# A change to a kernel

A Trainium2 kernel in raw Bass. Each change is traced through the code before it is run; then its result is given, and at the end why.

## The inputs

From the reference program:

~~~python
D_MODEL = 1024
BATCH = 1
SEQ = 1024
DEPTH = 2
GRID_W = 64
CTX_LEN = 256
HEAD_DIM = 64
ROPE_THETA = 10000.0
NORM_EPS = 1e-6
Q_BLOCK = 128
MIX_WIDTH = D_MODEL
A_HEADS = (MIX_WIDTH // 2) // (2 * HEAD_DIM)
A_QK = A_HEADS * 2 * HEAD_DIM
A_VDIM = 2 * HEAD_DIM
A_WIDTH = A_HEADS * A_VDIM
B_HEADS = (MIX_WIDTH // 2) // HEAD_DIM
B_WIDTH = B_HEADS * HEAD_DIM
NA_ROWS = 8
NA_COLS = 16
EVEN_IN = 2 * A_QK + A_WIDTH + 3 * B_WIDTH
C_HEADS = (MIX_WIDTH // 2) // HEAD_DIM
C_KV_HEADS = 2
C_REP = C_HEADS // C_KV_HEADS
C_Q = C_HEADS * HEAD_DIM
C_KV = C_KV_HEADS * HEAD_DIM
WINDOW = 128
D_HEADDIM = 64
D_INNER = MIX_WIDTH // 2
D_HEADS = D_INNER // D_HEADDIM
D_GROUPS = 2
D_HPG = D_HEADS // D_GROUPS
D_STATE = 128
D_CONV = 5
D_XBC = D_INNER + 2 * D_GROUPS * D_STATE
SSD_CHUNK = 128
ODD_IN = C_Q + 2 * C_KV + D_XBC + D_INNER + 2 * D_HEADS
N_EXPERTS = 16
EXPERT_FF = D_MODEL
CAPACITY_FACTOR = 2
~~~

The reference program's inputs, by name, type and shape:

~~~text
x: float32 [1, 1024, 1024]
c: float32 [1, 1024]
ctx: float32 [1, 256, 1024]
c_ctx: float32 [1024]
l0_w_mod: float32 [1024, 6144]
l0_b_mod: float32 [6144]
l0_g_pre_mix: float32 [1024]
l0_g_post_mix: float32 [1024]
l0_g_pre_ffn: float32 [1024]
l0_g_post_ffn: float32 [1024]
l0_w_in: float32 [1024, 3072]
l0_w_out: float32 [1024, 1024]
l0_lam_q1: float32 [64]
l0_lam_k1: float32 [64]
l0_lam_q2: float32 [64]
l0_lam_k2: float32 [64]
l0_subln_g: float32 [128]
l0_rpb: float32 [8, 15, 31]
l0_w_router: float32 [1024, 16]
l0_w_gate: float32 [16, 1024, 1024]
l0_w_up: float32 [16, 1024, 1024]
l0_w_down: float32 [16, 1024, 1024]
l1_w_mod: float32 [1024, 6144]
l1_b_mod: float32 [6144]
l1_g_pre_mix: float32 [1024]
l1_g_post_mix: float32 [1024]
l1_g_pre_ffn: float32 [1024]
l1_g_post_ffn: float32 [1024]
l1_w_in: float32 [1024, 2320]
l1_w_out: float32 [1024, 1024]
l1_sinks: float32 [8]
l1_conv_w: float32 [5, 1, 1024]
l1_conv_b: float32 [1024]
l1_a_log_f: float32 [8]
l1_a_log_b: float32 [8]
l1_dt_bias_f: float32 [8]
l1_dt_bias_b: float32 [8]
l1_d_skip: float32 [8]
l1_gnorm_g: float32 [512]
l1_w_router: float32 [1024, 16]
l1_w_gate: float32 [16, 1024, 1024]
l1_w_up: float32 [16, 1024, 1024]
l1_w_down: float32 [16, 1024, 1024]
~~~

## The kernel

This version passes the check below. Parts that the changes do not touch are left out, as marked.

~~~python
from contextlib import ExitStack
import math
import concourse.bass as bass
from concourse import mybir
F32 = mybir.dt.float32
I32 = mybir.dt.int32
U32 = mybir.dt.uint32
ALU = mybir.AluOpType
ACT = mybir.ActivationFunctionType
AX = mybir.AxisListType
P = 128
BANK = 512
D = 1024
KD = D // P
SEQ, CTX = 1024, 256
NTX, NTC = SEQ // P, CTX // P
# ... lines 17 to 22 left out
HD = 64
START = 1
SCALE = HD ** -0.5
class Signals:
# ... lines 27 to 29 left out
    def new(self):
        self.count += 1
        return self.stack.enter_context(self.nc.semaphore(f"signal{self.count}"))
# ... lines 33 to 47 left out
class Stage:
# ... lines 49 to 53 left out
    def sb(self, name, shape, dt=F32):
        return self.stack.enter_context(self.nc.sbuf_tensor(f"{self.name}_{name}", shape, dt))
    def ps(self, name, shape, dt=F32):
        return self.stack.enter_context(self.nc.psum_tensor(f"{self.name}_{name}_ps", shape, dt))
    def sem(self, name):
        s = Stage.signals.take()
        self.sems.append(s)
        return s
    def renew(self, sp):
        Stage.signals.renew(sp)
    def pool_sem(self, K, name):
        return K.stack.enter_context(self.nc.semaphore(f"{self.name}_{name}"))
# ... lines 66 to 69 left out
class Ahead:
    def __init__(self, nc, K, name, side=None):
        self.nc, self.K, self.name, self.side, self.stack = nc, K, name, side, ExitStack()
    def __enter__(self):
        return self
    def sb(self, name, shape, dt=F32):
        return self.stack.enter_context(self.nc.sbuf_tensor(f"{self.name}_{name}", shape, dt, side=self.side))
    def sem(self, name):
        return Stage.signals.take()
# ... lines 79 to 83 left out
        self.eng, self.sem, self.before, self.base, self.n = eng, sem, 0, 0, 0
# ... lines 85 to 89 left out
        self.before, self.n, self.per = self.before + self.n, 0, per
# ... lines 91 to 109 left out
class FirstLoads(Ahead):
    SLOTS = 4
    HALF = NT // 2
# ... lines 113 to 139 left out
class RestOfModulation:
    SLOTS = 4
    def __init__(self, nc, st, K, rest, accs, name="mod", places=None, w_in=None):
# ... lines 143 to 151 left out
        self.w_in = [st.sem(f"{name}_w_in{s}") for s in range(self.slots)] if w_in is None else w_in
# ... lines 153 to 158 left out
        for a, (_, b_mod, _) in enumerate(self.rest):
# ... lines 160 to 197 left out
class AttentionAhead(Ahead):
    PREP = [(which, list(range(j, min(j + 4, NT)))) for which in range(2) for j in range(0, NT, 4)]
    def __init__(self, nc, K, proj, rope, subln_g, lam_vectors):
        super().__init__(nc, K, "attn_a_ahead", side="right")
        sb, sem = self.sb, self.sem
# ... lines 203 to 207 left out
        self.rope_in, self.const_in, self.rope_done, self.t_done, self.t_out, self.dve_step, self.pool_step = (sem(n) for n in (
# ... lines 209 to 211 left out
    def load_constants(self, eng):
# ... lines 213 to 215 left out
        for j, vec in enumerate(self.lam_vectors):
            eng.dma_start(self.lv[:, j, :], vec.rearrange("(a n) -> a n", a=1).broadcast_to([P, HD])).then_inc(self.const_in, 16)
# ... lines 218 to 230 left out
    def turn(self, pe, T, at):
        which, tiles = self.PREP[at]
        rotated, raw = ((self.qr, self.q), (self.kr, self.k))[which]
        pe.wait_ge(self.rope_done, START + 2)
        if at >= 2:
            pe.wait_ge(self.t_out, START + at - 1)
# ... lines 237 to 239 left out
    def turned(self, act, T, at):
        which, tiles = self.PREP[at]
        act.wait_ge(self.t_done, START + at + 1)
        to = (self.qT, self.kT)[which][0][:, tiles[0] * P:(tiles[-1] + 1) * P]
        self.nc.scalar.activation(to, T[at % 2][:, 0:len(tiles), :].rearrange("p a b -> p (a b)"), ACT.Copy,
                                  scale=SCALE if which == 0 else 1.0).then_inc(self.t_out, 1)
def project(nc, K, begun, following, res, mod, w_in, proj, window_bias):
    ROUNDS = w_in.shape[1] // BANK
    SLOTS, ORDER, PAIRS = FirstLoads.SLOTS, FirstLoads.ORDER, FirstLoads.HALF
    HALF, COLS = KD // 2, BANK // 2
# ... lines 250 to 253 left out
    with Stage(nc, "proj0") as st:
# ... lines 255 to 266 left out
        Z, W = st.ps("z", [P, BANK]), st.ps("w", [P, BANK])
        T = tp[0]
# ... lines 269 to 286 left out
        with nc.Block() as block:
# ... lines 288 to 320 left out
            def _(act):
# ... lines 322 to 328 left out
                def normed(i):
# ... lines 330 to 338 left out
                    nc.scalar.activation(xn[:, i % 2], xt[:, s], ACT.Copy, scale=ms[:, i:i + 1]).then_inc(xn_done, 1)
                def keep(b):
                    act.wait_ge(mm_done, START + b * STEPS + 1)
                    after(act, dve_out, 3 * b)
                    nc.scalar.activation(kept[:, 0], X[b % 2][:, left], ACT.Copy).then_inc(act_out, 1)
                    act.wait_ge(mm_done, START + b * STEPS + 2)
                    nc.scalar.activation(kept[:, 1], Z[:, left], ACT.Copy).then_inc(act_out, 1)
                    act.wait_ge(mm_done, START + b * STEPS + 3)
                    nc.scalar.activation(kept[:, 2], X[b % 2][:, left], ACT.Copy).then_inc(act_out, 1)
                def last_quarter(b):
# ... lines 349 to 352 left out
                    nc.scalar.activation(ob[:, b % 2, 1, left], X[b % 2][:, left], ACT.Copy).then_inc(act_out, 1)
# ... lines 354 to 388 left out
            def _(pe):
# ... lines 390 to 397 left out
                def step(b, n):
# ... lines 399 to 401 left out
                    if n == 0:
# ... lines 403 to 408 left out
                        to, by, at = x, [hT[:, k, a] for k in range(HALF)], [w[:, s, k, left] for k in range(HALF)]
                    elif n == 1:
# ... lines 411 to 418 left out
                        to, by, at = Z, [rows[:, 0, k, sums] for k in range(HALF)], [cols[:, s, 0, k, :] for k in range(HALF)]
                    elif n == 2:
# ... lines 421 to 423 left out
                        to, by, at = x, [rows[:, 1, k, sums] for k in range(HALF)], [cols[:, s, 1, k, :] for k in range(HALF)]
                    elif n == 3:
                        pe.wait_ge(act_out, START + 4 * b + 2)
                        to, by, at = Z, [rows[:, 2, k, sums] for k in range(HALF)], [w[:, s, HALF + k, right] for k in range(HALF)]
                    elif n == 4:
                        pe.wait_ge(act_out, START + 4 * b + 3)
                        to, by, at = x, [hT[:, k, c] for k in range(HALF)], [w[:, s, k, right] for k in range(HALF)]
                    elif n == 5:
                        after(pe, dve_out, 3 * b)
                        to, by, at = W, [hT[:, HALF + k, a] for k in range(HALF)], [w[:, s, HALF + k, left] for k in range(HALF)]
                    else:
# ... lines 435 to 437 left out
                        to, by, at = x, [hT[:, HALF + k, c] for k in range(HALF)], [cols[:, s, 2, k, :] for k in range(HALF)]
# ... lines 439 to 557 left out
class Constants:
    def __init__(self, nc, stack):
        self.stack = stack
        self.ident = stack.enter_context(nc.sbuf_tensor("ident", [P, P], F32))
# ... lines 562 to 564 left out
        with Stage(nc, "const") as st:
            filled = st.sem("filled")
            with nc.Block() as block:
                @block.gpsimd
                def _(pool):
                    nc.gpsimd.memset(self.neg_half[:], -0.5).then_inc(filled, 1)
                    nc.gpsimd.memset(self.eps[:], EPS).then_inc(filled, 1)
                    nc.gpsimd.memset(self.ident[:], 0.0).then_inc(filled, 1)
# ... lines 573 to 578 left out
    to = dst[:].rearrange("p t (n two) -> p t n two", two=2)
# ... lines 580 to 585 left out
def differential_attention(nc, K, first, following, proj, layer_idx, out, rest):
    H = 4
    V0 = 2 * BANK
    LAM_INIT = 0.8 - 0.6 * math.exp(-0.3 * layer_idx)
    ITEMS = H * NT
    AHEAD = 3
    SLOTS = 3
# ... lines 593 to 597 left out
    def rounds(t):
        first, n = (0, NT) if t < NTX else (NTX, NTC)
        return [list(range(j, min(j + 4, first + n))) for j in range(first, first + n, 4)]
    PREP = first.PREP
# ... lines 602 to 604 left out
    chunk_at, turn_at = [0], [len(PREP)]
# ... lines 606 to 608 left out
    with Stage(nc, "attn_a") as st:
# ... lines 610 to 617 left out
        aT = st.sb("aT", [P, NT, P])
# ... lines 619 to 628 left out
        S = [[st.ps(f"s{s}{m}", [P, BANK]) for m in range(2)] for s in range(2)]
        T = [st.ps(f"t{s}", [P, 4, P]) for s in range(2)]
        O = st.ps("o", [P, BANK])
        const_in, rope_done, t_done, t_out, q_in, k_in = first.const_in, first.rope_done, first.t_done, first.t_out, first.q_in, first.k_in
        (s_done, r_done, c_done, a_done, o_done, o_out, lam_sum, lam_exp, dve_step, pool_step) = (st.sem(n) for n in (
# ... lines 634 to 641 left out
        with nc.Block() as block:
            @block.sync
            def _(sp):
                def load_qk(h):
                    if h >= 2:
                        sp.wait_ge(t_done, START + turn_at[(h - 2) * NT + len(PREP) + 1])
                    first.load_qk(sp, h)
                def load_v(h):
                    if h >= 2:
                        sp.wait_ge(o_done, START + (h - 1) * NT)
# ... lines 652 to 668 left out
            def _(pool):
                link = Link(pool, pool_step)
                def rotate(h, sources):
                    s = h % 2
                    for src, dst, loaded in sources:
                        pool.wait_ge(loaded[s], START + 16 * (h // 2 + 1))
                        pool.wait_ge(t_done, START + turn_at[(h - 1) * NT] if h >= 2 else START + len(PREP))
                        rotate_pairs(nc.gpsimd, link, src[s], dst, cos, sin, t1, t2)
                        pool.sem_inc(rope_done, 1)
                def normalise(h, first=0, end=NT):
                    s, n = h % 2, end - first
                    part = ob[:, s, first:end]
                    pool.wait_ge(o_out, START + h * NT + end)
# ... lines 682 to 685 left out
                    pool.dma_start(out.rearrange("(t p) n -> p t n", p=P)[:, first:end, h * P:(h + 1) * P], part).then_inc(stored[s], 16)
# ... lines 687 to 700 left out
            def _(act):
                act.wait_ge(lam_sum, START + 1)
                nc.scalar.activation(ls[:], ls[:], ACT.Exp).then_inc(lam_exp, 1)
                def prep_out(h, which, tiles, at):
# ... lines 705 to 707 left out
                    here = T[at % 2][:, 0:len(tiles), :].rearrange("p a b -> p (a b)")
                    if h == H and which == 0 and tiles[0] < NTX:
                        to, here = following.by_block_of_queries(to), following.by_block_of_queries(here, of_rows=True)
                    nc.scalar.activation(to, here, ACT.Copy, scale=SCALE if which == 0 else 1.0).then_inc(t_out, 1)
# ... lines 712 to 718 left out
                def transposed(n, j):
                    tiles, at = rounds(n % NT)[j], turn_at[n] + j
                    act.wait_ge(t_done, START + at + 1)
                    nc.scalar.activation(aT[:, tiles[0]:tiles[-1] + 1, :], T[at % 2][:, 0:len(tiles), :], ACT.Copy).then_inc(t_out, 1)
                def output(n):
                    h, t = divmod(n, NT)
                    act.wait_ge(o_done, START + n + 1)
# ... lines 726 to 729 left out
                    nc.scalar.activation(sq[:, n % 2], O[:, 0:P], ACT.Square, scale=r[:, n % 4, 0:1],
                                         accum_out=ms[:, h % 2, t:t + 1]).then_inc(o_out, 1)
# ... lines 732 to 756 left out
            def _(dve):
# ... lines 758 to 774 left out
                def reciprocals(n):
                    for m in range(2):
                        dve.wait_ge(exp_done[m], START + n + 1)
                    if n >= 4:
                        dve.wait_ge(o_out, START + n - 3)
# ... lines 780 to 784 left out
                def combine(n):
# ... lines 786 to 788 left out
                    if n >= 2:
                        dve.wait_ge(t_done, START + turn_at[n - 2] + len(rounds((n - 2) % NT)))
# ... lines 791 to 819 left out
            def _(pe):
                def prepare(h, which, tiles, at):
# ... lines 822 to 828 left out
                    pe.wait_ge(t_out, START + at - 1)
# ... lines 830 to 832 left out
                def score(n, j):
                    h, t = divmod(n, NT)
                    i, first, (c, w) = chunk_at[n] + j, keys(t)[0], chunks(t)[j]
                    if j == 0:
                        pe.wait_ge(t_out, START + (turn_at[(h - 1) * NT + len(PREP) + 1] if h else len(PREP)))
# ... lines 838 to 840 left out
                    for m in range(2):
                        mm = nc.tensor.matmul(S[i % 2][m][:, 0:w], qT[h % 2][m * HD:(m + 1) * HD, t * P:(t + 1) * P],
                                              kT[h % 2][m * HD:(m + 1) * HD, first + c:first + c + w], start=True, stop=True)
                    mm.then_inc(s_done, 1)
                def turn_round(n, j):
                    t, at = n % NT, turn_at[n] + j
                    if j == 0:
                        pe.wait_ge(a_done, START + n + 1)
                    pe.wait_ge(t_out, START + at - 1)
                    for i, kt in enumerate(rounds(t)[j]):
                        c = kt * P - keys(t)[0]
                        mm = nc.tensor.transpose(T[at % 2][:, i, :], a[:, n % 2, c:c + P], K.ident[:])
                    mm.then_inc(t_done, 1)
                def weigh_values(n, j):
# ... lines 855 to 857 left out
                    pe.wait_ge(t_out, START + turn_at[n] + j + 1)
                    if j == 0 and n >= 1:
                        pe.wait_ge(o_out, START + n)
                    last = rounds(t)[-1][-1]
                    for kt in rounds(t)[j]:
                        mm = nc.tensor.matmul(O[:, 0:P], aT[:, kt, :], v[:, h % 2, kt, :], start=(kt * P == keys(t)[0]), stop=(kt == last))
                    if kt == last:
                        mm.then_inc(o_done, 1)
# ... lines 866 to 868 left out
                for n in range(ITEMS):
                    ahead = n + AHEAD
                    todo = [j for j in range(len(chunks(ahead % NT)))] if ahead < ITEMS else []
                    turns = len(rounds(n % NT))
# ... lines 873 to 878 left out
                    for which, tiles in prep_of(n):
                        prepare(n // NT + 1, which, tiles, turn_at[n] + turns)
# ... lines 881 to 887 left out
GRID = 64
LINE, BIASES = 96, 8 * 15
ROWS_IN, COLS_IN = 8, 16
# ... lines 891 to 895 left out
class WindowBias:
# ... lines 897 to 905 left out
    def spread(self, sp):
# ... lines 907 to 909 left out
        for h in range(8):
            last = 1 if h == 7 else 0
            sp.dma_start(table[:, h * 15 * LINE:(h + 1) * 15 * LINE + last], zeros[:, 0:15 * LINE + last]).then_inc(self.cleared, 16)
# ... lines 913 to 922 left out
        for h in range(8):
# ... lines 924 to 926 left out
            for j, c in enumerate(BIAS_BLOCKS):
# ... lines 928 to 945 left out
class NearAhead(Ahead):
# ... lines 947 to 963 left out
    def load_bias(self, eng, i, to, done):
        for half in range(2):
            for r in range(ROWS_IN):
                row = ROWS_IN * half + r
                seen = min(max(row - 4, 0), 8)
                at, rel = (seen - 4 * half) * KEY_COLS, (seen - row + 7) * KEY_COLS
# ... lines 970 to 972 left out
class BandAhead(Ahead):
# ... lines 974 to 978 left out
    def load_qk(self, sp):
        for h2 in range(2):
            sp.dma_start(self.q[:, 0:NTX, h2 * HD:(h2 + 1) * HD], self.rows[:, 0:NTX, h2 * 4 * HD:(h2 * 4 + 1) * HD]).then_inc(self.q_in, 16)
        sp.dma_start(self.k[:], self.rows[:, :, BANK:BANK + P]).then_inc(self.k_in, 16)
class MixAhead(Ahead):
# ... lines 984 to 992 left out
    def load_chunk(self, eng, k, to, done):
        if k in self.from_rows or self.from_turned[0]:
            eng.dma_start(to[:], self.w_out[k * P:(k + 1) * P, :]).then_inc(done, 16)
        else:
            for m in range(2):
                first = (m * 4 + k) * HD
                eng.dma_start(to[m * HD:(m + 1) * HD, :], self.w_out[first:first + HD, :]).then_inc(done, 16)
# ... lines 1000 to 1002 left out
def local_attention(nc, K, kind, proj, sinks=None, first=None, following=None):
    near = kind == "near"
    PAIRS = 4
    NL = 3
    W = NL * P + CTX
    NQ = NT if near else NTX
    ITEMS = PAIRS * NQ
    AHEAD = 3
    SLOTS = 4
    HEADS = 2 if near else 1
    VT = 4 * BLOCKS_ACROSS + NTC if near else NT
# ... lines 1014 to 1019 stand in the diff
        if near:
            half, c = divmod(t, BLOCKS_ACROSS)
            return 3 * half + (0, 1, 1, 2)[c]
        return {0: 0, 7: 2}.get(t, 1)
    def span(t):
# ... lines 1025 to 1033 stand in the diff
        return local + ([(ctx, SEQ + ctx - NL * P, c + w - ctx)] if c + w > ctx else [])
    def rounds(t):
# ... lines 1036 to 1043 stand in the diff
    PREP = Q_PREP + K_PREP if near else Q_PREP
    FIRST = [] if near else Q_PREP + K_PREP
    def tile(n):
        return (n + NTX) % NQ if near else n % NQ
    def prep_of(n):
        i, t = divmod(n, NQ)
        return [PREP[t - 1]] if i + 1 < PAIRS and 1 <= t <= len(PREP) else []
    chunk_at, turn_at = [0], [len(FIRST)]
    for n in range(ITEMS):
        chunk_at.append(chunk_at[n] + len(chunks(tile(n))))
        turn_at.append(turn_at[n] + len(rounds(tile(n))) + len(prep_of(n)))
    def prepared(i):
        return turn_at[(i - 1) * NQ + len(PREP) + 1] if i else len(FIRST)
    def turned_by(engine, at):
        return (at + 1 - engine) // 2
    with Stage(nc, "attn_" + kind) as st:
        v = st.sb("v", [P, BUFS, VT, P])
        if near:
            q, k = [first.q, st.sb("q", [P, NT, P])], [first.k, st.sb("k", [P, NT, P])]
            qT, kT = [first.qT, st.sb("qT", [P, ROWS])], [first.kT, st.sb("kT", [P, ROWS])]
        else:
            q, k = [first.q, st.sb("q1", [P, NT, P])], [first.k]
# ... lines 1066 to 1087 stand in the diff
        rows = proj.rearrange("(t p) n -> p t n", p=P)
        if near:
            bias_in = [first.bias_in, st.sem("bias_in")]
        else:
            sunk = st.sem("sunk")
            sink = st.sb("sink", [P, 2, PAIRS])
            nsink = st.sb("nsink", [P, 2, PAIRS])
        with nc.Block() as block:
            @block.sync
            def _(sp):
                def load_qk(i):
                    s = i % 2
                    if i >= (3 if near else 2):
                        sp.wait_ge(t_done, START + prepared(i - 2))
                    if near:
                        sp.dma_start(q[s][:], rows[:, :, Q0 + i * P:Q0 + (i + 1) * P]).then_inc(q_in[s], 16)
                        sp.dma_start(k[s][:], rows[:, :, K0 + i * P:K0 + (i + 1) * P]).then_inc(k_in[s], 16)
                    else:
                        for h2 in range(2):
                            at = Q0 + (h2 * PAIRS + i) * HD
                            sp.dma_start(q[s][:, 0:NQ, h2 * HD:(h2 + 1) * HD], rows[:, 0:NQ, at:at + HD]).then_inc(q_in[s], 16)
# ... lines 1109 to 1113 left out
                def load_v(i):
                    if i >= 2:
                        sp.wait_ge(o_done, START + (i - 1) * NQ)
# ... lines 1117 to 1123 left out
                if not near:
# ... lines 1125 to 1133 left out
                for i in range(PAIRS):
                    if i + 2 < PAIRS:
                        load_qk(i + 2)
                        if near:
# ... lines 1138 to 1143 left out
            def _(pool):
                link = Link(pool, pool_step)
                if near:
                    nc.gpsimd.memset(bias[1][:], NEG).then_inc(ready, 1)
                else:
# ... lines 1149 to 1169 left out
                    for n in range(ITEMS):
                        sink_column(n)
            def copy_turned(eng, at, to, here, scale):
                if at % 2 == 0:
                    eng.wait_ge(t_done, START + at + 1)
                    nc.scalar.activation(to, here, ACT.Copy, scale=scale).then_inc(t_out[0], 1)
                else:
                    eng.wait_ge(t_done, START + at + 1)
                    nc.vector.tensor_scalar(to, here, scale, None, ALU.mult).then_inc(t_out[1], 1)
            def prep_out(eng, i, which, tiles, at):
                to = (qT[i % 2], kT[i % BUFS])[which][:, tiles[0] * P:(tiles[-1] + 1) * P]
                here = T[at % 3][:, 0:len(tiles), :].rearrange("p a b -> p (a b)")
                if near and which == 0 and tiles[0] < NTX:
                    to, here = first.by_block_of_queries(to), first.by_block_of_queries(here, of_rows=True)
                copy_turned(eng, at, to, here, SCALE if which == 0 else 1.0)
            def turned(eng, n, j):
# ... lines 1186 to 1191 stand in the diff
                def exp(n, m):
                    s, (first, end) = n % SLOTS, span(tile(n))
                    act.wait_ge(copied[m], START + chunk_at[n + 1])
                    if n >= SLOTS:
                        act.wait_ge(r_done, START + n - SLOTS + 1)
                    if not near:
                        act.wait_ge(sunk, START + n + 1)
# ... lines 1199 to 1209 stand in the diff
                for n in range(AHEAD - 1):
                    exp(n, 0)
                    exp(n, 1)
# ... lines 1213 to 1220 stand in the diff
                            turned(act, n, j)
                    if waiting:
                        exp(ahead, waiting.pop(0))
                    if 3 in mine:
                        turned(act, n, 3)
                    for m in waiting:
                        exp(ahead, m)
                    for which, tiles in prep_of(n):
# ... lines 1229 to 1235 stand in the diff
                def scores(n, j, m):
                    s, (c, w) = n % SLOTS, chunks(tile(n))[j]
                    i, pair = chunk_at[n] + j, n // NQ
                    dve.wait_ge(s_done, START + i + 1)
                    if not near and n % NQ == 0 and j == 0 and m == 0:
                        dve.wait_ge(ready, START + 1)
                    if near and tile(n) == 0 and j == 0 and m == 0:
                        dve.wait_ge(bias_in[pair % 2], START + 16 * 4 * ROWS_IN * (pair // 2 + 1))
                    if j >= 1:
                        dve.wait_ge(copied[m], START + i)
                        first = nmx[:, s, m:m + 1]
                    else:
# ... lines 1248 to 1254 stand in the diff
                        nc.vector.tensor_tensor_reduce(e[:, s, m, c:c + w], S[i % 2][m][:, 0:w],
                                                       bias[pair % BUFS][:, m % HEADS, bias_class(tile(n)), c:c + w], -1.0, first,
                                                       ALU.add, ALU.min, nmx[:, s, m:m + 1]).then_inc(copied[m], 1)
                def reciprocals(n):
                    for m in range(2):
                        dve.wait_ge(exp_done[m], START + n + 1)
                    if n >= 4:
                        dve.wait_ge(o_out, START + n - 3)
                    nc.vector.reciprocal(r[:, n % 4, :], sums[:, n % SLOTS, :]).then_inc(r_done, 1)
                    dve.wait_ge(r_done, START + n + 1)
# ... lines 1265 to 1272 stand in the diff
                        here, by = (x.rearrange("p (r w) -> p r w", w=COLS_IN) for x in (here, by))
                    nc.vector.tensor_tensor(to, here, by, ALU.mult).then_inc(o_out, 1)
                for at, (which, tiles) in enumerate(FIRST):
                    if at % 2 == 1:
                        prep_out(dve, 0, which, tiles, at)
                for n in range(AHEAD):
# ... lines 1279 to 1282 left out
                for n in range(ITEMS):
                    ahead = n + AHEAD
                    todo = list(range(len(chunks(tile(ahead))))) if ahead < ITEMS else []
                    mine = [j for j in range(len(rounds(tile(n)))) if (turn_at[n] + j) % 2 == 1]
# ... lines 1287 to 1296 left out
                    if n + 1 < ITEMS:
# ... lines 1298 to 1301 left out
                    for which, tiles in prep_of(n):
                        at = turn_at[n + 1] - 1
                        if at % 2 == 1:
                            prep_out(dve, n // NQ + 1, which, tiles, at)
                output(ITEMS - 1)
            @block.tensor
            def _(pe):
                def slot_free(at):
                    if at >= 3:
                        pe.wait_ge(t_out[(at - 3) % 2], START + (at - 3) // 2 + 1)
                def prepare(i, which, tiles, at):
                    if which == 0:
                        pe.wait_ge(q_in[i % 2], START + (16 * ((i + 1) // 2) if near else 32 * (i // 2 + 1)))
                        src = q[i % 2]
                    else:
                        pe.wait_ge(k_in[i % BUFS], START + (16 * ((i + 1) // 2) if near else 16))
                        src = k[i % BUFS]
                    slot_free(at)
                    for j, t in enumerate(tiles):
                        mm = nc.tensor.transpose(T[at % 3][:, j, :], src[:, t, :], K.ident[:])
                    mm.then_inc(t_done, 1)
                def score(n, j):
                    i, t = n // NQ, tile(n)
                    at, (c, w) = chunk_at[n] + j, chunks(t)[j]
                    if n % NQ == 0 and j == 0:
                        for s in range(2):
                            after(pe, t_out[s], turned_by(s, prepared(i)))
# ... lines 1329 to 1332 left out
                    for to, first, width in runs(t, c, w):
                        for m in range(2):
                            out, seen = S[at % 2][m][:, to - c:to - c + width], kT[i % BUFS][m * HD:(m + 1) * HD, first:first + width]
                            if near and c == 0:
                                out = out.rearrange("p (r w) -> p r w", w=KEY_COLS)
                                seen = kT[i % BUFS][m * HD:(m + 1) * HD, 0:SEQ].rearrange("p (r w) -> p r w", w=GRID)[
                                    :, 4 * half:4 * half + KEY_ROWS, KEY_COL0[across]:KEY_COL0[across] + KEY_COLS]
                            mm = nc.tensor.matmul(out, qT[i % 2][m * HD:(m + 1) * HD, t * P:(t + 1) * P], seen, start=True, stop=True)
                    mm.then_inc(s_done, 1)
                def turn_round(n, j):
                    at = turn_at[n] + j
                    if j == 0:
# ... lines 1345 to 1368 stand in the diff
                    for j in range(len(chunks(tile(n)))):
                        score(n, j)
                for n in range(ITEMS):
                    ahead = n + AHEAD
                    todo = list(range(len(chunks(tile(ahead))))) if ahead < ITEMS else []
                    turns = len(rounds(tile(n)))
                    for j in range(min(turns, 3)):
                        turn_round(n, j)
                    for j in todo:
# ... lines 1378 to 1384 stand in the diff
                        weigh_values(n, j)
def mix_out(nc, name, K, first, tiles, mixed, mod, g_post, g_pre, res, normed, moe, listed, down=None):
    HALF = KD // 2
    ROWS0 = first.from_rows[0] * P
    STEPS = 7
    PAIRS = tiles // 2
    SEQUENCE = [t for p in range(NTX // 2) for t in (p, p + NTX // 2)] + list(range(NTX, tiles))
    ORDER = list(first.from_turned) + list(first.from_rows)
    left, right = slice(0, BANK), slice(BANK, D)
    with Stage(nc, name) as st:
# ... lines 1395 to 1423 left out
        TO = st.ps("to", [P, HALF, P])
        TX = [st.ps(f"tx{h}", [P, 4, P]) for h in range(2)]
        X = [st.ps(f"x{s}", [P, BANK]) for s in range(2)]
        Z, W = st.ps("z", [P, BANK]), st.ps("w", [P, BANK])
        L = st.ps("l", [P, BANK])
        (wr_in, late_in, vec_in, vec_done, to_done, o_out, mm_done, act_out, dve_out, cols_done, sums_done, ms1, rs1, r_done, x_done, ms2, rs2, xn_done, tx_done, hv, ha,
         strips_done, strips_out, l_done, mx_done, ex_done, aff_done, at_done, af_done, filled, zeros_in, dve_step, pool_step) = (st.sem(n) for n in (
             "wr_in late_in vec_in vec_done to_done o_out mm_done act_out dve_out cols_done sums_done ms1 rs1 r_done x_done ms2 rs2 xn_done tx_done hv ha "
# ... lines 1432 to 1438 left out
        def listed_at(n):
            group, tile = divmod(SEQUENCE[n], NTX // 2)
            return listed.lane(group), slice(tile * P, (tile + 1) * P)
# ... lines 1442 to 1445 left out
        with nc.Block() as block:
# ... lines 1447 to 1501 left out
            def _(act):
                def keep(p, i, bank, step):
                    act.wait_ge(mm_done, START + STEPS * p + step + 1)
                    after(act, dve_out, 3 * p)
                    nc.scalar.activation(part[:, i], bank[:], ACT.Copy).then_inc(act_out, 1)
                def last_quarter(p):
# ... lines 1508 to 1512 left out
                    nc.scalar.activation(y[:, n % 4, left], X[p % 2][:], ACT.Copy).then_inc(act_out, 1)
# ... lines 1514 to 1522 left out
                def scaled(n):
# ... lines 1524 to 1527 left out
                    nc.scalar.activation(xn[:, slot, :], xr[:, slot, :], ACT.Copy, scale=rs[:, slot, 1:2]).then_inc(xn_done, 1)
# ... lines 1529 to 1543 left out
                def copy_strips(n):
                    act.wait_ge(strips_done, START + n + 1)
                    after(act, l_done, n)
                    nc.scalar.activation(strips[:], TX[1][:, 0, :], ACT.Copy).then_inc(strips_out, 1)
# ... lines 1548 to 1587 left out
            def _(dve):
                link = Link(dve, dve_step)
                top, low = [w[k] for k in ORDER[:HALF]], [w[k] for k in ORDER[HALF:]]
                def turned_rows(n):
# ... lines 1592 to 1595 left out
                    dve.sem_inc(o_out, 1)
# ... lines 1597 to 1720 left out
            def _(pe):
                def turn_rows(n):
                    pe.wait_ge(o_in[n % 2], START + 16 * (n // 2 + 1))
                    if n >= 1:
                        pe.wait_ge(o_out, START + n)
# ... lines 1726 to 1728 left out
                def step(p, i):
# ... lines 1730 to 1732 left out
                    if i == 0:
# ... lines 1734 to 1737 left out
                        to, by, at = x, [turned[:, j, a] for j in range(HALF)], [top[j][:, left] for j in range(HALF)]
                    elif i == 1:
                        if p == 0 and w_late:
                            pe.wait_ge(late_in, START + 16)
                        pe.wait_ge(o_out, START + 2 * p + 1)
                        if p:
                            pe.wait_ge(dve_out, START + 3 * (p - 1) + 1)
                        to, by, at = W, [rows_a[:, j, :] for j in range(HALF)], [low[j][:, left] for j in range(HALF)]
                    elif i == 2:
# ... lines 1747 to 1751 left out
                        to, by, at = Z, [sums[:, p % 2, 0, j, :] for j in range(HALF)], [cols[:, 0, j, :] for j in range(HALF)]
                    elif i == 3:
# ... lines 1754 to 1756 left out
                        to, by, at = x, [sums[:, p % 2, 1, j, :] for j in range(HALF)], [cols[:, 1, j, :] for j in range(HALF)]
                    elif i == 4:
                        pe.wait_ge(act_out, START + 4 * p + 2)
                        to, by, at = Z, [sums[:, p % 2, 2, j, :] for j in range(HALF)], [low[j][:, right] for j in range(HALF)]
                    elif i == 5:
# ... lines 1762 to 1764 left out
                        to, by, at = x, [turned[:, j, c] for j in range(HALF)], [top[j][:, right] for j in range(HALF)]
                    else:
# ... lines 1767 to 1769 left out
                        to, by, at = x, [rows_c[:, j, :] for j in range(HALF)], [cols[:, 2, j, :] for j in range(HALF)]
# ... lines 1771 to 1796 left out
                def turn_affinity(n):
                    pe.wait_ge(aff_done, START + n + 1)
                    nc.tensor.transpose(L[0:E, P:2 * P], ex[:], K.ident[:]).then_inc(at_done, 1)
# ... lines 1800 to 1840 left out
class Listed(Ahead):
    HALF = SEQ // 2
# ... lines 1843 to 1849 left out
class Choice:
    HALF = Listed.HALF
    def __init__(self, nc, st, K, with_ctx, listed, bank):
        self.nc, self.K, self.with_ctx = nc, K, with_ctx
# ... lines 1854 to 1860 left out
        self.first = st.sb("first", [P, E])
# ... lines 1862 to 1893 left out
        first, second = self.lane(0), self.lane(1)
# ... lines 1895 to 1918 left out
    SLOTS = 3
# ... lines 1920 to 1967 left out
def experts(nc, name, K, with_ctx, listed, normed, mod, g_pre, w_gate, w_up, w_down, moe, following, out=None, down=None, last_third=None):
    N = CAPX + (CAPC if with_ctx else 0)
    HALF = 4
# ... lines 1971 to 1973 left out
    with Stage(nc, name) as st:
# ... lines 1975 to 2027 left out
        with nc.Block() as block:
# ... lines 2029 to 2151 left out
            def _(act):
# ... lines 2153 to 2173 left out
                with act.Fori(0, E - 1 if ends else E) as e:
# ... lines 2175 to 2179 left out
                    nc.scalar.activation(y[:, 0:BANK], Y[0][:], ACT.Copy, scale=wt[:]).then_inc(ya, 1)
                    if with_ctx:
                        act.wait_ge(yc_done, START + e + 2)
                        nc.scalar.activation(yc[:], YC[:, 0:D // 4], ACT.Copy, scale=wtc[:]).then_inc(yc_out, 1)
# ... lines 2184 to 2349 left out
class Kept:
    def __init__(self, nc, stack):
        def sb(name, shape):
            return stack.enter_context(nc.sbuf_tensor(f"kept_{name}", shape, F32))
# ... lines 2354 to 2359 left out
def front(nc, K, kept, first, res, proj, moe):
    SLOTS = FrontAhead.SLOTS
# ... lines 2362 to 2367 left out
    with Stage(nc, "front") as st:
# ... lines 2369 to 2388 left out
        T = [tp[0][0], tp[0][1], tp[1][0]]
# ... lines 2390 to 2403 left out
        with nc.Block() as block:
# ... lines 2405 to 2450 left out
            def _(act):
# ... lines 2452 to 2466 left out
                def normed(t):
# ... lines 2468 to 2470 left out
                    nc.scalar.activation(xn[:, t % 2], x_of(t), ACT.Copy, scale=ms[:, t:t + 1]).then_inc(xn_done, 1)
# ... lines 2472 to 2488 left out
                def fill_pad(c, part):
# ... lines 2490 to 2494 left out
                    nc.scalar.activation(pad[:, to:to + width], pb[n % 4][:, 0:width], ACT.Copy).then_inc(padded, 1)
# ... lines 2496 to 2647 left out
def scan(nc, K, kept, w_in, proj, d_skip, gnorm_g, rope, out, following):
# ... lines 2649 to 2661 left out
    seen, ends = {}, {}
# ... lines 2663 to 2669 left out
    with Stage(nc, "scan") as st:
# ... lines 2671 to 2676 left out
        last = st.sb("last", [P, 2, H8])
# ... lines 2678 to 2698 left out
        ST, OF, YD, F = (st.ps(n, [P, BANK]) for n in ("st", "of", "yd", "f"))
# ... lines 2700 to 2707 left out
        w_sem, k_in, q_out, o_out = ([st.sem(f"{n}{s}") for s in range(2)] for n in ("w_in", "k_in", "q_out", "o_out"))
# ... lines 2709 to 2726 left out
        with nc.Block() as block:
            @block.sync
            def _(sp):
# ... lines 2730 to 2745 left out
                for j, t in enumerate(order):
                    sp.wait_ge(o_done, START + j + 1)
                    sp.dma_start(out[t * P:(t + 1) * P, INNER:2 * INNER], o[:, j % 2, :]).then_inc(o_out[j % 2], 16)
# ... lines 2749 to 2752 left out
                for s in range(2):
                    sp.wait_ge(o_out[s], START + 16 * NTX // 2)
# ... lines 2755 to 2787 left out
            def _(act):
# ... lines 2789 to 2807 left out
                def filled(f):
# ... lines 2809 to 2812 left out
                    else:
                        if t >= 2:
                            act.wait_ge(q_out[t % 2], START + 16 * (t // 2))
                        nc.scalar.activation(qk[:, t % 2, 0:BANK], F[:], ACT.Copy).then_inc(f_out, 1)
# ... lines 2817 to 2843 left out
            def _(dve):
# ... lines 2845 to 2886 left out
                def normed(j):
# ... lines 2888 to 2891 left out
                    if j >= 2:
                        dve.wait_ge(o_out[j % 2], START + 16 * (j // 2))
# ... lines 2894 to 2896 left out
                    v.then_inc(o_done, 1)
# ... lines 2898 to 2984 left out
        K = Constants(nc, stack)
# ... lines 2986 to 3049 left out
~~~

## The check

Each version is built for the chip and then run in the instruction-level simulator with its race detector on. The run must end, and the outputs must be finite and agree with the reference within bounds. A version can fail by a data race, a semaphore race, a deadlock, NaN or inf, wrong values, a read of memory that it has not written, or a refusal by the build. The simulator fills memory that was never written with NaN and refuses most reads of bytes that still belong to an earlier tile.

## Change 1, to the kernel above

~~~diff
--- before.py
+++ after.py
@@ -1014,6 +1014,7 @@
     BUFS = 2 if near else 1
     Q0, K0, V0 = (NEAR_Q, NEAR_Q + BANK, NEAR_Q + 2 * BANK) if near else (0, 512, 640)
     BIG = 3.0e38
+    FACTOR = None
     def start(t):
         return min(max(t - NL // 2, 0), NTX - NL)
     def bias_class(t):
@@ -1025,9 +1026,7 @@
         return (0, W) if t < NTX else (NL * P, W)
     def chunks(t):
         first, end = span(t)
-        if near:
-            return ([(0, NL * P)] if first == 0 else []) + [(NL * P, CTX)]
-        return [(c, min(BANK, end - c)) for c in range(first, end, BANK)]
+        return ([(0, NL * P)] if first == 0 else []) + [(NL * P, CTX)]
     def runs(t, c, w):
         local = [(c, start(t) * P + c, min(c + w, NL * P) - c)] if c < NL * P else []
         ctx = max(c, NL * P)
@@ -1036,8 +1035,10 @@
         half, across = divmod(t, BLOCKS_ACROSS)
         seen = [(c * P, 4 * across + half + c if near else start(t) + c) for c in range(NL)] if t < NTX else []
         seen += [(NL * P + c * P, VT - NTC + c) for c in range(NTC)]
-        every = [(m, c, vt, n == 0, n == len(seen) - 1) for n, (c, vt) in enumerate(seen) for m in range(2)]
+        every = [(m, c, vt, n == 0, n == len(seen) - 1) for n, (c, vt) in enumerate(seen) for m in range(2)] + [FACTOR]
         return [every[j:j + 4] for j in range(0, len(every), 4)]
+    def factor_of(n):
+        return len([entry for group in rounds(tile(n)) for entry in group]) - 1
     MOST = 2 * (NL + NTC)
     Q_PREP = [(0, list(range(j, min(j + 4, NQ)))) for j in range(0, NQ, 4)]
     K_PREP = [(1, list(range(j, min(j + 4, NT)))) for j in range(0, NT, 4)]
@@ -1066,22 +1067,20 @@
             qT, kT = [st.sb(f"qT{s}", [P, NQ * P]) for s in range(2)], [st.sb("kT", [P, ROWS])]
         bias = [first.bias, st.sb("bias", [P, 2, 2 * len(BIAS_BLOCKS), NL * P])] if near else [st.sb("bias", [P, HEADS, 3, W])]
         e = st.sb("e", [P, SLOTS, 2, W + 1])
-        aT = st.sb("aT", [P, MOST, P])
+        aT = st.sb("aT", [P, MOST + 1, P])
         turned_out = following.turned
-        rT = st.sb("rT", [P, 2, P])
         nmx = st.sb("nmx", [P, SLOTS, 2])
         sums = st.sb("sums", [P, SLOTS, 2])
         r = st.sb("r", [P, 4, 2])
         rw = st.sb("rw", [P, 4, 2, HD])
         S = [[st.ps(f"s{s}{m}", [P, BANK]) for m in range(2)] for s in range(2)]
         T = [st.ps(f"tr{s}", [P, 4, P]) for s in range(3)]
-        O = st.ps("o", [P, 2, 2, P])
+        O = st.ps("o", [P, 2, P])
         (ready, s_done, r_done, rw_done, t_done, o_done, o_out, pool_step, dve_step, const_in) = (st.sem(n) for n in (
             "ready s_done r_done rw_done t_done o_done o_out pool_step dve_step const_in").split())
         q_in, k_in, v_in = ([st.sem(f"{n}{s}") for s in range(2)] for n in ("q_in", "k_in", "v_in"))
         if not near:
             q_in[0], k_in[0] = first.q_in, first.k_in
-        rT_done = st.sem("rT_done")
         copied = [st.sem(f"copied{m}") for m in range(2)]
         exp_done = [st.sem(f"exp_done{m}") for m in range(2)]
         t_out = [st.sem(f"t_out{s}") for s in range(2)]
@@ -1186,6 +1185,8 @@
                 seen = rounds(tile(n))[j]
                 to = aT[:, 4 * j:4 * j + len(seen), :].rearrange("p a b -> p (a b)")
                 at = turn_at[n] + j
+                if FACTOR in seen and n >= 1:
+                    eng.wait_ge(o_out, START + n)
                 copy_turned(eng, at, to, T[at % 3][:, 0:len(seen), :].rearrange("p a b -> p (a b)"), 1.0)
             @block.scalar
             def _(act):
@@ -1199,11 +1200,6 @@
                         end = W + 1
                     nc.scalar.activation(e[:, s, m, first:end], e[:, s, m, first:end], ACT.Exp, bias=nmx[:, s, m:m + 1], scale=-1.0,
                                          accum_out=sums[:, s, m:m + 1]).then_inc(exp_done[m], 1)
-                def turned_factor(n):
-                    act.wait_ge(o_done, START + n + 1)
-                    if n >= 2:
-                        act.wait_ge(o_out, START + n - 1)
-                    nc.scalar.activation(rT[:, n % 2, :], O[:, n % 2, 1, :], ACT.Copy).then_inc(rT_done, 1)
                 for at, (which, tiles) in enumerate(FIRST):
                     if at % 2 == 0:
                         prep_out(act, 0, which, tiles, at)
@@ -1213,8 +1209,6 @@
                 for n in range(ITEMS):
                     ahead = n + AHEAD - 1
                     waiting = [m for m in range(2) if ahead < ITEMS]
-                    if n >= 1:
-                        turned_factor(n - 1)
                     mine = [j for j in range(len(rounds(tile(n)))) if (turn_at[n] + j) % 2 == 0]
                     for j in mine:
                         if j < 3:
@@ -1229,7 +1223,6 @@
                         at = turn_at[n + 1] - 1
                         if at % 2 == 0:
                             prep_out(act, n // NQ + 1, which, tiles, at)
-                turned_factor(ITEMS - 1)
             @block.vector
             def _(dve):
                 link = Link(dve, dve_step)
@@ -1248,7 +1241,7 @@
                         first = BIG if near else nsink[:, m, pair:pair + 1]
                         if n >= SLOTS:
                             dve.wait_ge(t_done, START + turn_at[n - SLOTS] + len(rounds(tile(n - SLOTS))))
-                    if near and c:
+                    if c:
                         nc.vector.tensor_scalar(e[:, s, m, c:c + w], S[i % 2][m][:, 0:w], -1.0, nmx[:, s, m:m + 1] if j else None,
                                                 ALU.mult, ALU.min, accum_out=nmx[:, s, m:m + 1]).then_inc(copied[m], 1)
                     else:
@@ -1265,8 +1258,10 @@
                     nc.vector.tensor_copy(rw[:, n % 4], r[:, n % 4, :].unsqueeze(2).to_broadcast([P, 2, HD])).then_inc(rw_done, 1)
                 def output(n):
                     i, t = n // NQ, tile(n)
-                    dve.wait_ge(rT_done, START + n + 1)
-                    to, here, by = turned_out[:, i, t * P:(t + 1) * P], O[:, n % 2, 0, :], rT[:, n % 2, :]
+                    at = turn_at[n] + len(rounds(t)) - 1
+                    dve.wait_ge(o_done, START + n + 1)
+                    dve.wait_ge(t_out[at % 2], START + at // 2 + 1)
+                    to, here, by = turned_out[:, i, t * P:(t + 1) * P], O[:, n % 2, :], aT[:, factor_of(n), :]
                     if near and t < NTX:
                         half, c = divmod(t, BLOCKS_ACROSS)
                         to = turned_out[:, i, half * BANK:(half + 1) * BANK].rearrange("p (r c w) -> p c r w", c=BLOCKS_ACROSS, w=COLS_IN)[:, c]
@@ -1345,24 +1340,28 @@
                         for m in range(2):
                             pe.wait_ge(exp_done[m], START + n + 1)
                     slot_free(at)
-                    for b, (m, c, _, _, _) in enumerate(rounds(tile(n))[j]):
-                        mm = nc.tensor.transpose(T[at % 3][:, b, :], e[:, n % SLOTS, m, c:c + P], K.ident[:])
+                    for b, entry in enumerate(rounds(tile(n))[j]):
+                        if entry is FACTOR:
+                            pe.wait_ge(rw_done, START + n + 1)
+                            mm = nc.tensor.transpose(T[at % 3][:, b, :], rw[:, n % 4].rearrange("p m c -> p (m c)"), K.ident[:])
+                        else:
+                            m, c = entry[:2]
+                            mm = nc.tensor.transpose(T[at % 3][:, b, :], e[:, n % SLOTS, m, c:c + P], K.ident[:])
                     mm.then_inc(t_done, 1)
                 def weigh_values(n, j):
                     i, at = n // NQ, turn_at[n] + j
                     if n % NQ == 0 and j == 0:
                         pe.wait_ge(v_in[i % BUFS], START + 16 * (1 + 4 * BLOCKS_ACROSS) * (i // 2 + 1) if near else START + 16)
+                    if n >= 1 and j == 0:
+                        pe.wait_ge(o_out, START + n)
                     pe.wait_ge(t_out[at % 2], START + at // 2 + 1)
-                    for b, (m, _, vt, first, last) in enumerate(rounds(tile(n))[j]):
-                        mm = nc.tensor.matmul(O[m * HD:(m + 1) * HD, n % 2, 0, :], v[:, i % BUFS, vt, m * HD:(m + 1) * HD], aT[:, 4 * j + b, :],
-                                         start=first, stop=last)
-                    if j == len(rounds(tile(n))) - 1:
-                        mm.then_inc(o_done, 1)
-                def turn_factor(n):
-                    pe.wait_ge(rw_done, START + n + 1)
-                    if n >= 1:
-                        pe.wait_ge(o_out, START + n)
-                    nc.tensor.transpose(O[:, n % 2, 1, :], rw[:, n % 4].rearrange("p m c -> p (m c)"), K.ident[:])
+                    for b, entry in enumerate(rounds(tile(n))[j]):
+                        if entry is not FACTOR:
+                            m, _, vt, first, last = entry
+                            mm = nc.tensor.matmul(O[m * HD:(m + 1) * HD, n % 2, :], v[:, i % BUFS, vt, m * HD:(m + 1) * HD], aT[:, 4 * j + b, :],
+                                                  start=first, stop=last)
+                            if last and m:
+                                mm.then_inc(o_done, 1)
                 for at, (which, tiles) in enumerate(FIRST):
                     prepare(0, which, tiles, at)
                 for n in range(AHEAD):
@@ -1378,7 +1377,6 @@
                         score(ahead, j)
                     for j in range(3, turns):
                         turn_round(n, j)
-                    turn_factor(n)
                     for which, tiles in prep_of(n):
                         prepare(n // NQ + 1, which, tiles, turn_at[n + 1] - 1)
                     for j in range(turns):
~~~

### Trace

1. The hunks, in order.
 - `FACTOR = None`: a marker entry.
 - `chunks`: the band now splits as (0,384),(384,256); near is unchanged.
 - `rounds`: FACTOR is appended last; `factor_of(n)` gives its index.
 - `aT` goes from MOST to MOST+1 blocks; `rT`, `rT_done` removed; `O` becomes [P,2,P].
 - `turned`: a wait on `o_out` where FACTOR is in the round.
 - ACT: `turned_factor` and its calls removed.
 - DVE `scores`: `if c:` now covers the band.
 - DVE `output`: waits on `o_done` and `t_out`, reads `aT[:, factor_of(n), :]`.
 - PE `turn_round`: transposes `rw` for FACTOR after `rw_done`.
 - PE `weigh_values`: takes the `o_out` wait, skips FACTOR, increments `o_done` at `last and m`.
 - PE: `turn_factor` and its call removed.

2. Space and banks. S holds four banks, T three, and O is 2*128*4 = 1024 bytes, one bank; eight in all. SBUF: `aT` gains 512 bytes per partition and `rT` returns 1024. Nothing here grows.

3. Chunks for the band. `span` is (0, 640), so both chunks exist for every tile, as before (512+128 was also two). For (384,256), `runs` skips `local` because c is not below 384, and gives (384, SEQ, 256). Widths 384 and 256 fit one bank. In `scores`, chunk j=0 has c=0 and takes the bias path with `nsink` as seed; j=1 takes `tensor_scalar` with `nmx` as the carried operand. The bias of the context columns is then not added; the code that fills it is left out. The form is the one near already uses at j=1.

4. Round shapes. A tile t<NTX has 5 blocks times 2 heads plus FACTOR = 11 entries, rounds of 4,4,3. FACTOR sits at index 10, slot `4*2+2` = 10, inside `aT`'s 11 blocks. A context tile has 2*2+1 = 5 entries, rounds of 4 and 1; FACTOR sits alone in round 1, slot 4. `factor_of` gives 10 and 4. Three T slots of four blocks hold every round. `turn_at` uses `len(rounds(...))`, so all counts follow.

5. `o_done` and accumulation. Both heads' last entries carry `last`; only m=1 satisfies `if last and m`, so there is one increment per item. Head 0 writes partitions 0-63 and head 1 writes 64-127; their start flags clear different quadrants, which the Trainium skill's PSUM page says are independent. Matmuls complete in program order, so the increment covers head 0 as well.

6. Can PE write O's bank while DVE reads it? Both halves share one bank. `weigh_values(n,0)` has `pe.wait_ge(o_out, START + n)`, meaning output(n-1) is complete, before the first matmul of n. `output(n)` waits `o_done` n+1. The factor transposes no longer touch O. That ordering closes the collision question.

7. `rw` and `e`. PE waits `rw_done` n+1 before transposing `rw[:, n % 4]`. `reciprocals(n)` rewrites a slot only after `o_out` n-3, and output(n-4) itself needs the copied factor. `e` reuse waits for `t_done` through the whole round list of n-SLOTS. Both hold.

8. Can the moved `rw_done` wait hang PE? `turn_round(n, last)` now precedes `score(n+3)`. If DVE ran scores(n+3) before reciprocals(n), it would. The DVE loop lines placing those calls (1279 to 1301) are left out. Likewise, where DVE turns the FACTOR round of n, its own output(n-1) must come earlier in its program. No verdict on either.

9. Who else overwrites the factor block while `output` reads it? The reader is DVE: `by = aT[:, factor_of(n), :]`. The new guard in `turned` is `if FACTOR in seen and n >= 1`. It protects only the round carrying FACTOR. From a full item to a full item, slot 10 is written only in the guarded round 2. From a context item to a full item the read slot is 4, but the full item's slot 4 lies in round j=1, `aT[:, 4:8]`, whose entries contain no FACTOR. Does the order occur? For near, `tile(n)` = (n+8) % 10: n=0 is tile 8, n=1 tile 9, n=2 tile 0. So item 1 is context and item 2 full.

10. Turn indices for near: FIRST is empty, so turn_at[0]=0. Item 0 has two rounds and no prep, so turn_at[1]=2. Item 1 has two rounds and one prep (t=1), so turn_at[2]=5. Item 2's rounds are at = 5, 6, 7. Round j=1 is at=6, even, so ACT copies it into `aT[:, 4:8]`. Item 1's factor is at=3, copied by DVE into slot 4, then read by DVE in output(1).

11. What could order ACT's copy at=6 after output(1)? ACT waits only `t_done` START+7.
 - PE issues that transpose in `turn_round(2,1)`. Its `slot_free(6)` waits `t_out[1]` >= START+2, which is the copy at=3, before output(1).
 - `slot_free(5)` waits for at=2, on ACT.
 - `exp_done` for item 2 comes from ACT's preamble.
 - The `rw_done` wait for item 2 stands in round 2, after round 1.
 - `weigh_values(1,0)` waits `o_out` START+1, which is output(0); the START+2 wait comes only in `weigh_values(2,0)`.
 - output(1) needs `o_done` 2, the end of PE's weigh_values(1), so no score wait before that point can carry it.
 - ACT's earlier exp(3) waits `copied` for item 3's scores, not `o_out`; its prep copy at=4 waits `t_done` only.

 Nothing links them, wherever DVE places output(1), since it follows weigh_values(1) in any case. The removed path would have given ACT `o_done` but still not `o_out`; earlier no DVE instruction read `aT`.

12. Effect: right after weigh_values(1), PE turns items at 5 and 6 while DVE runs output(1). ACT may write item 2's probabilities over the factor of item 1 during the read. The same pattern recurs at items 11 to 12, 21 to 22 and 31 to 32, with parities depending on `turn_at`. The band has no context tiles, so it is free of this.

13. Weighing. The certain finding is an unordered ACT write and DVE read of `aT[:, 4]` at near items 1 and 2, which a race detector should report. A hang depends on unseen DVE order and ranks below it; wrong values would need the unlucky timing. The forecast is a data race.

Verdict before the run: it fails with a data race (chance of passing: 6 in 100).

### Result

The version failed with a data race.

~~~text
RaceCondition: Single-core race (core 0)
WRITE(attn_near_aT) without proper synchronization with prior op READ(attn_near_aT) which is DVE instruction #562, but this WRITE is only synchronized with DVE instructions through #553.
Prior Instruction I-6973 : DVE TensorTensor wait:S[signal110]>=3 out=[dt.float32@mix0_ahead_turned_set+1152:[[5120, 128], [1, 128]]] in=[dt.float32@attn_near_o_ps_set+128:[[256, 128], [1, 128]], dt.float32@attn_near_aT_set+512:[[1408, 128], [1, 128]]] op=AluOpType.mult  update:S[signal95]++1
Current Instruction I-6559 : ACT Activation wait:S[signal93]>=8 out=[dt.float32@attn_near_aT_set+512:[[1408, 128], [1, 512]]] in=[dt.float32@attn_near_tr0_ps_set:[[512, 128], [1, 512]], 0, 1, 0] func=ActivationFunctionType.Copy  update:S[signal109]++1
~~~

## Trying a fix

Steps 9 to 11 found this fault: DVE #562 is output(1), reading `attn_near_aT_set+512`, block 4; I-6559 is the ACT copy at=6, waiting only on signal93>=8 (`t_done`). A repair must guard whichever round overwrites the previous item's factor block.

~~~diff
--- before.py
+++ after.py
@@ -1186,5 +1186,5 @@
                 to = aT[:, 4 * j:4 * j + len(seen), :].rearrange("p a b -> p (a b)")
                 at = turn_at[n] + j
-                if FACTOR in seen and n >= 1:
+                if n >= 1 and (FACTOR in seen or factor_of(n - 1) // 4 == j):
                     eng.wait_ge(o_out, START + n)
                 copy_turned(eng, at, to, T[at % 3][:, 0:len(seen), :].rearrange("p a b -> p (a b)"), 1.0)
~~~

Item 2's round 1 now waits for `o_out` START+2, after output(1); items 12, 22 and 32 repeat that parity and get the same guard. Output(1) needs copies through at=3, not at=6, so ACT's earlier wait should not close a cycle. The message shows output(1) issued before that copy, which supports this. Left-out DVE order in later items or the band, or band values hidden by the first fault, remain risks. A pass is likely. Chance of passing: 86 in 100.

The patched version passed the check.

The pass confirms that the widened guard closes the race; the patched version was not run on a chip. It cures the fault, but ACT's copy at=6 gives up its overlap with output(1). The kept `FACTOR in seen` adds waits that no factor needs, as in item 10's round 1. The forecast's "items 12, 22 and 32 repeat that parity" is false for 32, where at=107 is odd, though the guard covers it.

## Why change 1 failed

The code decides it: a write must be ordered after the earlier read of the same bytes, and the position of those bytes follows item n-1, not item n. The wait belongs to the round that covers the previous factor. Before the change the factor sat in `rT`, whose writer waited for `o_out` from n = 2 on.

A chip is exposed too (not run): the Trainium skill's architecture page says engines run in parallel and unsynchronised access is a real hazard.

The trace in hindsight. Step 9 decided it; steps 10 and 11 reached the exact pair.

Step 11, "`exp_done` for item 2 comes from ACT's preamble", is false: `range(AHEAD - 1)` covers items 0 and 1, and exp(2) runs in the loop at n=0. The conclusion survives.

Step 12, "The same pattern recurs at items 11 to 12, 21 to 22 and 31 to 32", is false for the last pair as an ACT write: turn_at[32] = 106 because the fourth pair has no preparations, so DVE makes the copy of round 1.

Step 8 rested on left-out lines. The patched version keeps the moved `rw_done` wait and completes, so the hang it left open does not occur in the simulator; the band bias of step 3 likewise gives no failure there.

To carry over. When data with a position that varies by item moves into a shared single buffer, find the next overwrite by where the previous item's data lies, order it after the last read by a wait or by an order that already holds, and check the transition between short and long items.
